# A change to a kernel

A Trainium2 kernel in Tile. Each change is traced through the code before it is run; then its result is given, and at the end why.

## The reference

~~~python
import math
import jax, jax.numpy as jnp
from jax import lax
import numpy as np
D_MODEL = 2048
BATCH = 1
SEQ = 256
DEPTH = 1
D_RNN = 2048
RNN_BLOCKS = 16
RNN_BLOCK_W = D_RNN // RNN_BLOCKS
CONV_W = 4
LRU_C = 8.0
HEAD_DIM = 128
HEADS_PER_GROUP = 8
DILATED_GROUPS = ((128, 1), (512, 4), (2048, 16))
N_GROUPS = len(DILATED_GROUPS)
N_ATTN_HEADS = N_GROUPS * HEADS_PER_GROUP
D_QKV = N_ATTN_HEADS * HEAD_DIM
D_ATTN_OUT = HEADS_PER_GROUP * HEAD_DIM
ATTN_BLOCK = 128
ROPE_THETA = 500000.0
ROT_DIM = HEAD_DIM // 4
NORM_EPS = 1e-6
SPLIT_SIZES = (D_RNN, D_RNN, D_QKV, D_QKV, D_QKV, D_ATTN_OUT, D_MODEL, D_MODEL)
D_IN_TOTAL = 2 * D_RNN + 3 * D_QKV + D_ATTN_OUT + 2 * D_MODEL
kernel_name = "hybrid_rglru_dilated_attn_block"
def rms_norm(x, g):
    xf = x.astype(jnp.float32)
    y = xf * lax.rsqrt(jnp.mean(xf * xf, axis=-1, keepdims=True) + NORM_EPS)
    return (y * g.astype(jnp.float32)).astype(x.dtype)
def split_columns(p):
    offs, acc = [], 0
    for s in SPLIT_SIZES[:-1]:
        acc += s
        offs.append(acc)
    return jnp.split(p, offs, axis=-1)
def partial_rope(t, pos):
    half = ROT_DIM // 2
    inv = jnp.exp(-math.log(ROPE_THETA) * jnp.arange(half, dtype=jnp.float32) * (2.0 / ROT_DIM))
    ang = pos.astype(jnp.float32)[:, None] * inv[None, :]
    cos = jnp.cos(ang)[None, :, None, :]
    sin = jnp.sin(ang)[None, :, None, :]
    tr = t[..., :ROT_DIM].astype(jnp.float32)
    t1, t2 = tr[..., :half], tr[..., half:]
    rot = jnp.concatenate([t1 * cos - t2 * sin, t2 * cos + t1 * sin], axis=-1)
    return jnp.concatenate([rot.astype(t.dtype), t[..., ROT_DIM:]], axis=-1)
def rg_lru(u, conv_w, conv_b, w_rg, b_rg, w_ig, b_ig, lru_lambda):
    B, S, C = u.shape
    xc = lax.conv_general_dilated(
        u, conv_w[:, None, :].astype(u.dtype), window_strides=(1,), padding=[(CONV_W - 1, 0)],
        dimension_numbers=("NWC", "WIO", "NWC"), feature_group_count=C) + conv_b
    xb = xc.reshape(B, S, RNN_BLOCKS, RNN_BLOCK_W)
    r = jax.nn.sigmoid(jnp.einsum('bsnc,ncd->bsnd', xb, w_rg).reshape(B, S, C) + b_rg)
    i = jax.nn.sigmoid(jnp.einsum('bsnc,ncd->bsnd', xb, w_ig).reshape(B, S, C) + b_ig)
    log_a = -LRU_C * r.astype(jnp.float32) * jax.nn.softplus(-lru_lambda.astype(jnp.float32))
    a = jnp.exp(log_a)
    b = jnp.sqrt(-jnp.expm1(2.0 * log_a)) * (i * xc).astype(jnp.float32)
    def combine(left, right):
        a1, b1 = left
        a2, b2 = right
        return a1 * a2, a2 * b1 + b2
    _, h = lax.associative_scan(combine, (a, b), axis=1)
    return h.astype(u.dtype)
def dilated_group_attention(q, k, v, window, dilation):
    B, S, H, D = q.shape
    L = S // dilation
    steps = window // dilation
    n_blk = -(-L // ATTN_BLOCK)
    Lp = n_blk * ATTN_BLOCK
    def to_blocks(t):
        t = t.reshape(B, L, dilation, H, D).transpose(0, 2, 1, 3, 4)
        t = jnp.pad(t, ((0, 0), (0, 0), (0, Lp - L), (0, 0), (0, 0)))
        return t.reshape(B, dilation, n_blk, ATTN_BLOCK, H, D)
    def with_prev(t):
        prev = jnp.pad(t, ((0, 0), (0, 0), (1, 0), (0, 0), (0, 0), (0, 0)))[:, :, :-1]
        return jnp.concatenate([prev, t], axis=3)
    qb = to_blocks(q).astype(jnp.float32)
    kk = with_prev(to_blocks(k)).astype(jnp.float32)
    vv = with_prev(to_blocks(v)).astype(jnp.float32)
    s = jnp.einsum('brnqhd,brnkhd->brnhqk', qb, kk) * (D ** -0.5)
    qi = jnp.arange(ATTN_BLOCK)[:, None]
    kj = jnp.arange(2 * ATTN_BLOCK)[None, :]
    dist = qi + ATTN_BLOCK - kj
    key_pos = jnp.arange(n_blk)[:, None, None] * ATTN_BLOCK + kj[None] - ATTN_BLOCK
    valid = (dist >= 0)[None] & (dist <= steps)[None] & (key_pos >= 0)
    s = jnp.where(valid[None, None, :, None], s, -1e30)
    m = jnp.max(s, axis=-1)
    p = jnp.exp(s - m[..., None])
    l = jnp.sum(p, axis=-1)
    o = jnp.einsum('brnhqk,brnkhd->brnqhd', p, vv) / jnp.swapaxes(l, -1, -2)[..., None]
    log_den = jnp.swapaxes(m + jnp.log(l), -1, -2)
    def from_blocks(t):
        rest = t.shape[4:]
        t = t.reshape((B, dilation, Lp) + rest)[:, :, :L]
        t = jnp.moveaxis(t, 1, 2)
        return t.reshape((B, S) + rest)
    return from_blocks(o), from_blocks(log_den)
def setup_inputs(seed: int = 0) -> dict:
    key = jax.random.key(seed)
    ks = jax.random.split(key, 16)
    f32 = jnp.float32
    nrm = lambda k, shape, scale: jax.random.normal(k, shape, f32) * scale
    u = jax.random.uniform(ks[8], (DEPTH, D_RNN), f32, 0.9, 0.999)
    s = u ** (1.0 / LRU_C)
    lru_lambda = jnp.log(s) - jnp.log1p(-s)
    return {
        "x": jax.random.normal(ks[0], (BATCH, SEQ, D_MODEL), f32),
        "ln_pre_g": 1.0 + nrm(ks[1], (DEPTH, D_MODEL), 0.02),
        "w_in": nrm(ks[2], (DEPTH, D_MODEL, D_IN_TOTAL), D_MODEL ** -0.5),
        "conv_w": nrm(ks[3], (DEPTH, CONV_W, D_RNN), CONV_W ** -0.5),
        "conv_b": nrm(ks[4], (DEPTH, D_RNN), 0.02),
        "w_rg": nrm(ks[5], (DEPTH, RNN_BLOCKS, RNN_BLOCK_W, RNN_BLOCK_W), RNN_BLOCK_W ** -0.5),
        "b_rg": nrm(ks[6], (DEPTH, D_RNN), 0.02),
        "w_ig": nrm(ks[7], (DEPTH, RNN_BLOCKS, RNN_BLOCK_W, RNN_BLOCK_W), RNN_BLOCK_W ** -0.5),
        "b_ig": nrm(ks[9], (DEPTH, D_RNN), 0.02),
        "lru_lambda": lru_lambda,
        "w_rnn_out": nrm(ks[10], (DEPTH, D_RNN, D_MODEL), D_RNN ** -0.5),
        "w_attn_out": nrm(ks[11], (DEPTH, D_ATTN_OUT, D_MODEL), D_ATTN_OUT ** -0.5),
        "w_o": nrm(ks[12], (DEPTH, D_MODEL, D_MODEL), D_MODEL ** -0.5),
        "ln_post_g": 1.0 + nrm(ks[13], (DEPTH, D_MODEL), 0.02),
    }
def reference(x, ln_pre_g, w_in, conv_w, conv_b, w_rg, b_rg, w_ig, b_ig, lru_lambda,
              w_rnn_out, w_attn_out, w_o, ln_post_g):
    B, S, _ = x.shape
    pos = jnp.arange(S)
    for layer in range(DEPTH):
        h = rms_norm(x, ln_pre_g[layer])
        proj = jnp.einsum('bsd,de->bse', h, w_in[layer])
        rnn_x, rnn_gate, q, k, v, attn_gate, g_rnn, g_attn = split_columns(proj)
        hr = rg_lru(rnn_x, conv_w[layer], conv_b[layer], w_rg[layer], b_rg[layer],
                    w_ig[layer], b_ig[layer], lru_lambda[layer])
        y_rnn = jnp.einsum('bsc,cd->bsd', hr * jax.nn.silu(rnn_gate), w_rnn_out[layer])
        q = partial_rope(q.reshape(B, S, N_ATTN_HEADS, HEAD_DIM), pos)
        k = partial_rope(k.reshape(B, S, N_ATTN_HEADS, HEAD_DIM), pos)
        v = v.reshape(B, S, N_ATTN_HEADS, HEAD_DIM)
        q = q.reshape(B, S, N_GROUPS, HEADS_PER_GROUP, HEAD_DIM)
        k = k.reshape(B, S, N_GROUPS, HEADS_PER_GROUP, HEAD_DIM)
        v = v.reshape(B, S, N_GROUPS, HEADS_PER_GROUP, HEAD_DIM)
        outs, dens = [], []
        for g, (window, dilation) in enumerate(DILATED_GROUPS):
            o_g, d_g = dilated_group_attention(q[:, :, g], k[:, :, g], v[:, :, g], window, dilation)
            outs.append(o_g)
            dens.append(d_g)
        alpha = jax.nn.softmax(jnp.stack(dens, axis=0), axis=0)
        o = jnp.sum(alpha[..., None] * jnp.stack(outs, axis=0), axis=0)
        o = o.reshape(B, S, D_ATTN_OUT).astype(x.dtype)
        y_attn = jnp.einsum('bsc,cd->bsd', o * jax.nn.silu(attn_gate), w_attn_out[layer])
        merged = jax.nn.sigmoid(g_rnn) * y_rnn + jax.nn.sigmoid(g_attn) * y_attn
        y = jnp.einsum('bsd,de->bse', merged, w_o[layer])
        x = x + rms_norm(y, ln_post_g[layer])
    return x
_drawn_inputs = setup_inputs
def setup_inputs(seed=0):
    import zlib
    import numpy as np
    out = dict(_drawn_inputs(seed))
    spreads = {}
    factors = {'b_rg': 8.0, 'b_ig': 8.0, 'ln_post_g': 3.925}
    for name, (base, spread) in spreads.items():
        noise = np.random.default_rng([zlib.crc32(name.encode()), seed]).standard_normal(out[name].shape)
        drawn = base * np.exp(spread * noise) if base else spread * noise
        out[name] = __import__('jax').numpy.asarray(drawn.astype(out[name].dtype))
    for name, factor in factors.items():
        out[name] = (out[name] * factor).astype(out[name].dtype)
    return out
~~~

## The kernel

This version passes the check below.

~~~python
import math
from contextlib import ExitStack
import concourse.bass as bass
import concourse.tile as tile
from concourse import mybir
from concourse._compat import with_exitstack
F32 = mybir.dt.float32
F32R = mybir.dt.float32r
AF = mybir.ActivationFunctionType
ALU = mybir.AluOpType
AX = mybir.AxisListType
P = 128
D = 2048
S = 256
NK = D // P
GRP = 512
HD = 128
NH = 8
NG = 3
ROT = 32
EPS = 1e-6
SCALE = HD ** -0.5
OFF_RX = 0
OFF_RG = 2048
OFF_Q = 4096
OFF_K = OFF_Q + 3072
OFF_V = OFF_K + 3072
OFF_AG = OFF_V + 3072
OFF_GR = OFF_AG + 1024
OFF_GA = OFF_GR + 2048
CW, CB, BR, BI, LAM, GP = 0, 4, 5, 6, 7, 8
NPAR = 9
WARM = 15
AHEAD = 3
@with_exitstack
def hybrid_block(ctx: ExitStack, tc: tile.TileContext, x, xt, par, g_post, w_in, w_rg, w_ig,
                 w_rnn_out, w_attn_out, w_o, masks, trig, out):
    nc = tc.nc
    ctx.enter_context(tc.manual_schedule(engines={mybir.EngineType.SP, mybir.EngineType.PE, mybir.EngineType.Activation, mybir.EngineType.DVE,
                                          mybir.EngineType.Pool}))
    const = ctx.enter_context(tc.tile_pool(name="const", bufs=1))
    big = ctx.enter_context(tc.tile_pool(name="big", bufs=1))
    raw = ctx.enter_context(tc.tile_pool(name="raw", bufs=3))
    spl = ctx.enter_context(tc.tile_pool(name="spl", bufs=4))
    work = ctx.enter_context(tc.tile_pool(name="work", bufs=2))
    ps_acc = ctx.enter_context(tc.tile_pool(name="ps_acc", bufs=2, space=bass.MemoryType.PSUM))
    ps_aux = ctx.enter_context(tc.tile_pool(name="ps_aux", bufs=4, space=bass.MemoryType.PSUM))
    NBIG = 28
    def bigt(name, dt=F32):
        return big.tile([P, 1024], dt, name=name, tag="big", bufs=NBIG)
    def split(src, name, eng=None):
        h, l = bigt(f"{name}h", F32R), bigt(f"{name}l", F32R)
        nc.scalar.activation(h, src, AF.Copy)
        (eng or nc.vector).tensor_tensor(l, src, h.bitcast(F32), op=ALU.subtract)
        return h, l
    def turn(dst, srcs, name):
        tr = work.tile([P, 2, 4, P], F32, name=f"tr{name}", tag="turn")
        for t in range(2):
            nc.vector.transpose(tr[:, t].rearrange("p e n -> p (e n)"), srcs[t])
        d4 = dst.rearrange("p (t b n) -> p t b n", t=2, b=4)
        for b in range(4):
            yield 1.0
            for e in range(4):
                nc.sync.dma_start(d4[e * 32:(e + 1) * 32, :, b, :], tr[b * 32:(b + 1) * 32, :, e, :])
    def split_turned(t, name):
        h, l = bigt(f"{name}h", F32R), bigt(f"{name}l", F32R)
        src, h4, l4 = (a.rearrange(f"p ({o}) -> p u c i", u=8, c=4, i=32)
                       for a, o in ((t, "u c i"), (h, "c u i"), (l, "c u i")))
        nc.scalar.activation(h4, src, AF.Copy)
        nc.vector.tensor_tensor(l4, src, h4.bitcast(F32), op=ALU.subtract)
        return h, l
    jobs = []
    now = [0]
    def tick():
        now[0] += 1
        heavy = True
        for job in list(jobs):
            if job[0] <= now[0] and (heavy or job[2]):
                heavy = heavy and job[2]
                step(job)
    def step(job):
        try:
            d = next(job[1])
            job[2] = isinstance(d, float)
            job[0] = now[0] + int(d)
        except StopIteration:
            jobs.remove(job)
    def spawn(gen):
        job = [now[0], gen, False]
        jobs.append(job)
        step(job)
    def finish_jobs():
        while jobs:
            tick()
    ones = const.tile([P, P], F32, name="ones")
    nc.gpsimd.memset(ones, 1.0)
    warm = ps_aux.tile([P, GRP], F32, name="warm", tag="aux")
    for _ in range(WARM):
        nc.tensor.matmul(warm[:, 0:P], ones, ones, start=True, stop=True)
    par_sb = const.tile([P, NPAR, NK], F32, name="par_sb")
    xh, xl = [], []
    sq = [bigt("sq0"), bigt("sq1")]
    nc.sync.dma_start(par_sb, par)
    def load_x(q, n):
        t, h, l = bigt(f"xr{q}"), bigt(f"xh{q}", F32R), bigt(f"xl{q}", F32R)
        for k0 in range(0, 4, n):
            r0 = q * 512 + k0 * P
            nc.sync.dma_start(t[:, k0 * S:(k0 + n) * S].rearrange("p (k n) -> p k n", n=S),
                              xt[r0:r0 + n * P, :].rearrange("(k p) n -> p k n", p=P))
            yield
        for k in range(4):
            s = slice(k * S, (k + 1) * S)
            gk = par_sb[:, GP, q * 4 + k:q * 4 + k + 1]
            nc.scalar.activation(h[:, s], t[:, s], AF.Copy, scale=gk)
            nc.vector.scalar_tensor_tensor(l[:, s], t[:, s], gk, h[:, s].bitcast(F32), op0=ALU.mult, op1=ALU.subtract)
            xh.append(h[:, s])
            xl.append(l[:, s])
            if k == 3:
                nc.gpsimd.tensor_tensor(sq[min(q, 1)], t, t, op=ALU.mult)
                if q:
                    nc.gpsimd.tensor_tensor(sq[0], sq[0], sq[1], op=ALU.add)
            if (k + 1) % n == 0 or n == 4:
                yield
    plan = []
    for half in range(2):
        for g in range(NG):
            c0 = g * 1024 + half * GRP
            plan += [(w_in, OFF_Q + c0, NK, f"q{g}{half}"), (w_in, OFF_K + c0, NK, f"k{g}{half}")]
        plan += [(w_in, OFF_V + g * 1024 + half * GRP, NK, f"v{g}{half}") for g in range(NG)]
        plan.append((w_in, OFF_AG + half * GRP, NK, f"ag{half}"))
    plan += [(w_in, OFF_GA + j * GRP, NK, f"ga{j}") for j in range(4)]
    for j in range(4):
        plan += [(w_in, OFF_RX + j * GRP, NK, f"rx{j}"), (w_in, OFF_RG + j * GRP, NK, f"rg{j}")]
        if j < 2:
            plan += [(w_attn_out, jj * GRP, 8, f"ao{jj}") for jj in (2 * j, 2 * j + 1)]
        elif j == 2:
            plan.append((w_in, OFF_GR, NK, "gr0"))
    plan += [(w_in, OFF_GR + j * GRP, NK, f"gr{j}") for j in range(1, 4)]
    plan += [(w_rnn_out, j * GRP, NK, f"ro{j}") for j in range(4)]
    plan += [(w_o, j * GRP, range(3), f"o{j}") for j in range(2)] + [(w_o, j * GRP, [3], f"o{j}") for j in range(2)]
    plan += [(w_o, j * GRP, NK, f"o{j}") for j in range(2, 4)]
    def raw_stream():
        first = True
        for w, col0, nk, tag in plan:
            for kq in range(nk // 4) if isinstance(nk, int) else nk:
                t = raw.tile([P, 4, GRP], F32, name=f"raw_{tag}_{kq}", tag="raw")
                n = 4 if not first else 1 if kq == 0 else 2
                xs = load_x(kq, n) if first else iter(())
                for k0 in range(0, 4, n):
                    next(xs, None)
                    r0 = (kq * 4 + k0) * P
                    nc.sync.dma_start(t[:, k0:k0 + n, :], w[r0:r0 + n * P, col0:col0 + GRP]
                                      .rearrange("(k p) n -> p k n", p=P))
                yield tag, kq * 4, n, t, xs
            first = False
    def weight_stream():
        raws, queue = raw_stream(), []
        while True:
            while len(queue) < 3:
                r = next(raws, None)
                if r is None:
                    break
                queue.append(r)
            if not queue:
                return
            tag, kk0, n, t, xs = queue[0]
            for k in range(0, 4, 2):
                h = spl.tile([P, 2, GRP], F32R, name=f"wh_{tag}_{kk0 + k}", tag="wh")
                l = spl.tile([P, 2, GRP], F32R, name=f"wl_{tag}_{kk0 + k}", tag="wl")
                m = min(n, 2)
                for i in range(0, 2, m):
                    next(xs, None)
                    src = t[:, k + i:k + i + m, :]
                    nc.scalar.activation(h[:, i:i + m, :], src, AF.Copy)
                    nc.vector.tensor_tensor(l[:, i:i + m, :], src, h[:, i:i + m, :].bitcast(F32), op=ALU.subtract)
                if k == 2:
                    queue.pop(0)
                    for r in raws:
                        queue.append(r)
                        break
                yield tag, kk0 + k, [(h[:, kk, :], l[:, kk, :]) for kk in range(2)]
    stream = weight_stream()
    ready = []
    def next_pair(tag):
        while len(ready) <= AHEAD:
            p = next(stream, None)
            if p is None:
                break
            ready.append(p)
        p = ready.pop(0)
        assert p[0] == tag
        return p[1], p[2]
    def mm_tok(acc, t, k, lh, ll, wh, wl, nk):
        ts = slice(t * P, (t + 1) * P)
        acc = acc[t] if isinstance(acc, list) else acc[:, t, :]
        nc.tensor.matmul(acc, lh[k][:, ts], wh, start=(k == 0), stop=False)
        nc.tensor.matmul(acc, lh[k][:, ts], wl, start=False, stop=False)
        nc.tensor.matmul(acc, ll[k][:, ts], wh, start=False, stop=(k == nk - 1))
    def proj_tok(lh, ll, nk, tag, acc=None, steps=None):
        if acc is None:
            acc = ps_acc.tile([P, 2, GRP], F32, name=f"acc_{tag}", tag="acc")
        for _ in range(steps or nk // 2):
            k0, pair = next_pair(tag)
            for kk, (wh, wl) in enumerate(pair):
                for t in range(2):
                    mm_tok(acc, t, k0 + kk, lh, ll, wh, wl, nk)
            tick()
        return acc
    def proj_chan(tag):
        acc = ps_acc.tile([P, 4, S], F32, name=f"acc_{tag}", tag="acc")
        for _ in range(NK // 2):
            k0, pair = next_pair(tag)
            for kk, (wh, wl) in enumerate(pair):
                k = k0 + kk
                for c in range(4):
                    cs = slice(c * P, (c + 1) * P)
                    nc.tensor.matmul(acc[:, c, :], wh[:, cs], xh[k], start=(k == 0 and c % 2 == 0),
                                     stop=False, skip_group_check=True)
                    nc.tensor.matmul(acc[:, c, :], wh[:, cs], xl[k], start=False, stop=False,
                                     skip_group_check=True)
                    nc.tensor.matmul(acc[:, c, :], wl[:, cs], xh[k], start=False, stop=(k == NK - 1),
                                     skip_group_check=True)
            tick()
        return acc
    mask_sb = const.tile([P, 2, GRP], F32, name="mask_sb")
    trig_sb = const.tile([P, 2, 2, ROT], F32, name="trig_sb")
    rstd = const.tile([P, 2], F32, name="rstd")
    rstd_bc = const.tile([P, S], F32, name="rstd_bc")
    def norm_stats(kind, acc):
        s = sq[0]
        nc.gpsimd.tensor_tensor(s[:, 0:512], s[:, 0:512], s[:, 512:1024], op=ALU.add)
        nc.gpsimd.tensor_tensor(s[:, 0:256], s[:, 0:256], s[:, 256:512], op=ALU.add)
        yield 5
        pb = ps_aux.tile([P, 512], F32, name="pb", tag="aux")
        nc.tensor.matmul(pb[:, 0:S], ones, s[:, 0:S], start=True, stop=True)
        for t in range(2):
            nc.tensor.matmul(pb[:, S + t:S + t + 1], s[:, t * P:(t + 1) * P], ones[:, 0:1], start=False, stop=True,
                             skip_group_check=True)
        for dst, src in ((rstd_bc, pb[:, 0:S]), (rstd, pb[:, S:S + 2])):
            nc.vector.tensor_scalar(dst, src, 1.0 / D, EPS, op0=ALU.mult, op1=ALU.add)
        for dst in (rstd_bc, rstd):
            nc.scalar.activation(dst, dst, AF.Sqrt)
            nc.vector.reciprocal(dst, dst)
        yield 1
        yield from qk_group(kind, 0, 0, acc)
    sp = const.tile([P, 4, NK], F32, name="sp")
    def softplus():
        lam = par_sb[:, LAM, :]
        e, z, z2, acc = (sp[:, i, :] for i in range(4))
        yield 3
        nc.vector.tensor_scalar(z, lam, -1.0, None, op0=ALU.mult)
        nc.vector.tensor_tensor(z, z, lam, op=ALU.max)
        nc.scalar.activation(e, z, AF.Exp, scale=-1.0)
        yield 1
        nc.vector.tensor_scalar(z, e, 2.0, None, op0=ALU.add)
        nc.vector.reciprocal(z, z)
        nc.vector.tensor_tensor(z, z, e, op=ALU.mult)
        nc.vector.tensor_tensor(z2, z, z, op=ALU.mult)
        nc.vector.tensor_scalar(acc, z2, 1.0 / 19, 1.0 / 17, op0=ALU.mult, op1=ALU.add)
        for n in (15, 13, 11, 9, 7, 5, 3, 1):
            nc.vector.tensor_tensor(acc, acc, z2, op=ALU.mult)
            nc.vector.tensor_scalar(acc, acc, 1.0 / n, None, op0=ALU.add)
            if n % 4 == 3:
                yield 2
        nc.vector.tensor_tensor(acc, acc, z, op=ALU.mult)
        nc.vector.tensor_scalar(e, lam, -1.0, 0.0, op0=ALU.mult, op1=ALU.max)
        nc.vector.scalar_tensor_tensor(e, acc, 2.0, e, op0=ALU.mult, op1=ALU.add)
        nc.vector.tensor_scalar(e, e, -8.0, None, op0=ALU.mult)
    def natural(ap):
        return ap.rearrange("p (l q r) -> p r q l", l=16, q=4, r=4)
    def classes(ap):
        return ap.rearrange("p (r q l) -> p r q l", l=16, q=4, r=4)
    hsv = {}
    def load_gates(j):
        gw = bigt(f"gw{j}")
        for i, w in enumerate((w_rg, w_ig)):
            nc.sync.dma_start(gw[:, i * 512:(i + 1) * 512].rearrange("p (n d) -> p n d", d=P),
                              w[j * 4:j * 4 + 4].rearrange("n c d -> c n d"))
        return gw
    def rnn_front(j, acc, gw, nsp):
        u, xc = bigt(f"u{j}"), bigt(f"xc{j}")
        for c in range(4):
            cs = slice(c * S, (c + 1) * S)
            nc.vector.tensor_tensor(natural(u[:, cs]), classes(acc[:, c, :]), classes(rstd_bc), op=ALU.mult)
        gwh, gwl = split(gw, f"gw{j}", nc.gpsimd)
        for c in range(4):
            yield 1
            n, c0 = j * 4 + c, c * S
            def pp(i):
                return par_sb[:, i, n:n + 1]
            nc.gpsimd.tensor_scalar(xc[:, c0:c0 + S], u[:, c0:c0 + S], pp(CW + 3), pp(CB), op0=ALU.mult, op1=ALU.add)
            for back in (1, 2, 3):
                nc.vector.scalar_tensor_tensor(xc[:, c0 + back:c0 + S], u[:, c0:c0 + S - back], pp(CW + 3 - back),
                                               xc[:, c0 + back:c0 + S], op0=ALU.mult, op1=ALU.add)
        yield 1
        xch, xcl = split(xc, f"xc{j}")
        yield 2
        rt, it = bigt(f"rt{j}"), bigt(f"it{j}")
        for c in range(4):
            if c:
                yield 1
            n = j * 4 + c
            cs = slice(c * S, (c + 1) * S)
            pg = ps_aux.tile([P, 2, S], F32, name=f"pg{n}", tag="aux")
            for i in range(2):
                ws = slice((i * 4 + c) * P, (i * 4 + c + 1) * P)
                nc.tensor.matmul(pg[:, i, :], gwh[:, ws], xch[:, cs], start=(i == 0), stop=False, skip_group_check=True)
                nc.tensor.matmul(pg[:, i, :], gwh[:, ws], xcl[:, cs], start=False, stop=False, skip_group_check=True)
                nc.tensor.matmul(pg[:, i, :], gwl[:, ws], xch[:, cs], start=False, stop=True, skip_group_check=True)
            nc.scalar.activation(rt[:, cs], pg[:, 0, :], AF.Sigmoid, bias=par_sb[:, BR, n:n + 1])
            nc.scalar.activation(it[:, cs], pg[:, 1, :], AF.Sigmoid, bias=par_sb[:, BI, n:n + 1])
        nc.gpsimd.tensor_tensor(it, it, xc, op=ALU.mult)
        yield 1
        a, th = bigt(f"a{j}"), bigt(f"th{j}")
        for c in range(4):
            if c == 2:
                yield 2
            n = j * 4 + c
            cs = slice(c * S, (c + 1) * S)
            nc.scalar.activation(a[:, cs], rt[:, cs], AF.Exp, scale=nsp[:, n:n + 1])
            nc.scalar.activation(th[:, cs], rt[:, cs], AF.Tanh, scale=nsp[:, n:n + 1])
        nc.gpsimd.tensor_tensor(rt, a, a, op=ALU.mult)
        yield 2
        nc.vector.scalar_tensor_tensor(th, rt, 1.0, th, op0=ALU.add, op1=ALU.mult)
        yield 1
        nc.scalar.activation(th, th, AF.Sqrt, scale=-1.0)
        yield 2
        nc.vector.tensor_tensor(it, it, th, op=ALU.mult)
        yield 1
        h = bigt(f"h{j}")
        hsv[j] = h
        for c in range(4):
            cs = slice(c * S, (c + 1) * S)
            nc.vector.tensor_tensor_scan(h[:, cs], a[:, cs], it[:, cs], 0.0, ALU.mult, ALU.add)
    rnn_h, rnn_l = {}, {}
    def rnn_back(j, acc):
        z = bigt(f"z{j}")
        z4 = z.rearrange("p (c n) -> p c n", n=S)
        nc.vector.tensor_tensor(z4, acc, rstd_bc.unsqueeze(1).to_broadcast([P, 4, S]), op=ALU.mult)
        sg = bigt(f"sg{j}")
        nc.scalar.activation(sg, z, AF.Sigmoid)
        nc.gpsimd.tensor_tensor(z, z, sg, op=ALU.mult)
        yield 2
        while j not in hsv:
            yield 1
        yield 1
        for c in range(4):
            cs = slice(c * S, (c + 1) * S)
            nc.vector.tensor_tensor(classes(z[:, cs]), classes(z[:, cs]), natural(hsv[j][:, cs]), op=ALU.mult)
        yield 1
        h, l = split(z, f"rn{j}", nc.gpsimd)
        for c in range(4):
            rnn_h[j * 4 + c] = h[:, c * S:(c + 1) * S]
            rnn_l[j * 4 + c] = l[:, c * S:(c + 1) * S]
    qkv = {}
    def qk_group(kind, g, half, acc):
        tr = bigt(f"{kind}T{g}{half}")
        hf = ROT // 2
        rs = []
        for t in range(2):
            if t:
                yield 1
            r = work.tile([P, 4, 4, 32], F32, name=f"{kind}r{g}{half}{t}", tag="rope")
            nc.scalar.activation(r.rearrange("p e h j -> p h e j"), acc[:, t, :].rearrange("p (h e j) -> p h e j", h=4, e=4),
                                 AF.Copy, scale=rstd[:, t:t + 1])
            m = work.tile([P, 2, 4, ROT], F32, name=f"{kind}m{g}{half}{t}", tag="ropem")
            rot = r[:, 0]
            cosb = trig_sb[:, t, 0, :].unsqueeze(1).to_broadcast([P, 4, ROT])
            nc.vector.tensor_tensor(m[:, 0], rot, cosb, op=ALU.mult)
            for o in range(2):
                sn = trig_sb[:, t, 1, o * hf:(o + 1) * hf].unsqueeze(1).to_broadcast([P, 4, hf])
                nc.vector.tensor_tensor(m[:, 1, :, o * hf:(o + 1) * hf], rot[:, :, (1 - o) * hf:(2 - o) * hf], sn,
                                        op=ALU.mult)
            nc.vector.tensor_tensor(rot, m[:, 0], m[:, 1], op=ALU.add)
            rs.append(r.rearrange("p e h j -> p (e h j)"))
        yield from turn(tr, rs, f"{kind}{g}{half}")
        yield 3
        if g == 0:
            qkv[kind, g, half] = tuple(a.rearrange("p (c n) -> p c n", c=4) for a in split_turned(tr, f"{kind}s{half}"))
        elif kind == "q":
            q = bigt(f"qc{g}{half}")
            nc.gpsimd.tensor_copy(q.rearrange("p (h u i) -> p u h i", h=4, u=8), tr.rearrange("p (u h i) -> p u h i", u=8, h=4))
            qkv[kind, g, half] = q.rearrange("p (h n) -> p h n", h=4)
        else:
            qkv[kind, g, half] = tr.rearrange("p (t b h i) -> p t b h i", t=2, b=4, h=4)
    def v_group(g, half, acc):
        v = bigt(f"v{g}{half}")
        v4 = v.rearrange("p (t h d) -> p t h d", t=2, d=HD)
        for t in range(2):
            nc.scalar.activation(v4[:, t].rearrange("p h d -> p (h d)"), acc[:, t, :], AF.Copy,
                                 scale=rstd[:, t:t + 1])
        qkv["v", g, half] = v4
    sgate = {}
    def attn_gate(half, acc):
        z = bigt(f"agz{half}")
        sg = bigt(f"ags{half}")
        z3, s3 = (a.rearrange("p (t n) -> p t n", n=GRP) for a in (z, sg))
        for t in range(2):
            nc.scalar.activation(z3[:, t], acc[:, t, :], AF.Copy, scale=rstd[:, t:t + 1])
            nc.scalar.activation(s3[:, t], acc[:, t, :], AF.Sigmoid, scale=rstd[:, t:t + 1])
        nc.vector.tensor_tensor(z, z, sg, op=ALU.mult)
        sgate[half] = z3
    prob, rden = {}, {}
    def scores(half, hh):
        h = half * 4 + hh
        rden[h] = const.tile([P, 2, 4], F32, name=f"rd{h}")
        (qh, ql), (kh, kl) = qkv["q", 0, half], qkv["k", 0, half]
        exs = []
        for t in range(2):
            if t:
                yield 1
            ts = slice(t * P, (t + 1) * P)
            st = rden[h][:, t]
            ss = ps_aux.tile([P, GRP], F32, name=f"ss{h}{t}", tag="aux")
            nc.tensor.matmul(ss[:, :S], qh[:, hh, ts], kh[:, hh, :], start=True, stop=False)
            nc.tensor.matmul(ss[:, :S], qh[:, hh, ts], kl[:, hh, :], start=False, stop=False)
            nc.tensor.matmul(ss[:, :S], ql[:, hh, ts], kh[:, hh, :], start=False, stop=True)
            for g in (1, 2):
                nc.tensor.matmul(ss[:, (g + 1) * P:(g + 2) * P], qkv["q", g, half][:, hh, ts],
                                 qkv["k", g, half][:, t, :, hh, :], start=True, stop=True)
            sm = work.tile([P, GRP], F32, name=f"sm{h}{t}", tag="sm")
            nc.vector.tensor_tensor_reduce(out=sm, in0=ss, in1=mask_sb[:, t], scale=1.0, scalar=-3e38, op0=ALU.add,
                                           op1=ALU.max, accum_out=st[:, 0:1])
            nc.vector.tensor_scalar(st[:, 1:2], st[:, 0:1], -SCALE, None, op0=ALU.mult)
            ex = work.tile([P, GRP], F32, name=f"ex{h}{t}", tag="ex")
            nc.scalar.activation(ex.rearrange("p (e c j) -> p c e j", e=4, c=4),
                                 sm.rearrange("p (c e j) -> p c e j", c=4, e=4),
                                 AF.Exp, bias=st[:, 1:2], scale=SCALE, accum_out=st[:, 2:3])
            exs.append(ex)
        yield 1
        nc.vector.reciprocal(rden[h][:, :, 3:4], rden[h][:, :, 2:3])
        pt = bigt(f"pt{h}")
        yield from turn(pt, exs, f"p{h}")
        yield 3
        prob[h] = bigt(f"pr{h}").rearrange("p (t c n) -> p t c n", t=2, c=4)
        for t in range(2):
            nc.gpsimd.tensor_copy(prob[h][:, t].rearrange("p c (b i) -> p b c i", b=4),
                                  pt[:, t * GRP:(t + 1) * GRP].rearrange("p (b c i) -> p b c i", b=4, c=4))
    aoh, aol = {}, {}
    og = {}
    def weighted(half, hh):
        h = half * 4 + hh
        if hh == 0:
            og[half] = [work.tile([P, 4, 4, 32], F32, name=f"og{half}{t}", tag="og") for t in range(2)]
        oo = ps_aux.tile([P, GRP], F32, name=f"oo{h}", tag="aux")
        for t in range(2):
            ts = slice(t * P, (t + 1) * P)
            for c, (g, kt) in enumerate(((0, 0), (0, 1), (1, t), (2, t))):
                nc.tensor.matmul(oo[:, ts], prob[h][:, t, c, :], qkv["v", g, half][:, kt, hh, :],
                                 start=(c == 0 and t == 0), stop=(c == 3), skip_group_check=True)
        for t in range(2):
            ts = slice(t * P, (t + 1) * P)
            nc.vector.scalar_tensor_tensor(og[half][t][:, :, hh, :], oo[:, ts].rearrange("p (e j) -> p e j", e=4),
                                           rden[h][:, t, 3:4],
                                           sgate[half][:, t, hh * HD:(hh + 1) * HD].rearrange("p (e j) -> p e j", e=4),
                                           op0=ALU.mult, op1=ALU.mult)
        if hh == 3:
            yield 1
            ot = bigt(f"ot{half}")
            yield from turn(ot, [o.rearrange("p e h j -> p (e h j)") for o in og[half]], f"o{half}")
            yield 3
            h, l = split_turned(ot, f"at{half}")
            for c in range(4):
                aoh[half * 4 + c], aol[half * 4 + c] = (a[:, c * S:(c + 1) * S] for a in (h, l))
    def after(n, gen):
        yield n
        yield from gen
    for half in range(2):
        for g in range(NG):
            if half == 0 and g == 0:
                spawn(norm_stats("q", proj_tok(xh, xl, NK, "q00")))
                nc.sync.dma_start(trig_sb, trig)
                nc.sync.dma_start(mask_sb, masks)
                spawn(qk_group("k", g, half, proj_tok(xh, xl, NK, "k00")))
            else:
                spawn(qk_group("q", g, half, proj_tok(xh, xl, NK, f"q{g}{half}")))
                spawn(qk_group("k", g, half, proj_tok(xh, xl, NK, f"k{g}{half}")))
        for hh in range(4):
            spawn(after(9, scores(half, hh)))
        for g in range(NG):
            v_group(g, half, proj_tok(xh, xl, NK, f"v{g}{half}"))
        attn_gate(half, proj_tok(xh, xl, NK, f"ag{half}"))
        for hh in range(4):
            spawn(after(2, weighted(half, hh)))
    def gate(j, nm):
        acc = proj_tok(xh, xl, NK, f"{nm}{j}")
        s = bigt(f"{nm}{j}").rearrange("p (t n) -> p t n", n=GRP)
        for t in range(2):
            nc.scalar.activation(s[:, t], acc[:, t, :], AF.Sigmoid, scale=rstd[:, t:t + 1])
        return s
    nsp = sp[:, 0, :]
    spawn(after(2, softplus()))
    ya = [gate(j, "ga") for j in range(4)]
    finish_jobs()
    def y_attn(j):
        acc = proj_tok(aoh, aol, 8, f"ao{j}")
        for t in range(2):
            nc.vector.tensor_tensor(ya[j][:, t], acc[:, t, :], ya[j][:, t], op=ALU.mult)
    gr = []
    for j in range(4):
        gw = load_gates(j)
        spawn(rnn_front(j, proj_chan(f"rx{j}"), gw, nsp))
        spawn(rnn_back(j, proj_chan(f"rg{j}")))
        if j < 2:
            y_attn(2 * j)
            y_attn(2 * j + 1)
        elif j == 2:
            gr.append(gate(0, "gr"))
    for j in range(1, 4):
        gr.append(gate(j, "gr"))
    finish_jobs()
    mh, ml = {}, {}
    def merge(j, acc):
        m3, mt, ms = gr[j], bigt(f"mt{j}"), []
        for t in range(2):
            if t:
                yield 1
            nc.vector.tensor_tensor(m3[:, t], acc[:, t, :], m3[:, t], op=ALU.mult)
            m = work.tile([P, GRP], F32, name=f"m{j}{t}", tag="ex")
            nc.vector.tensor_tensor(m.rearrange("p (e c j) -> p c e j", e=4, c=4), *(
                a[:, t].rearrange("p (c e j) -> p c e j", c=4, e=4) for a in (m3, ya[j])), op=ALU.add)
            ms.append(m)
        yield from turn(mt, ms, f"m{j}")
        yield 3
        h, l = split_turned(mt, f"m{j}")
        for c in range(4):
            mh[j * 4 + c], ml[j * 4 + c] = (a[:, c * S:(c + 1) * S] for a in (h, l))
    gp = [bigt(f"gp{i}") for i in range(2)]
    xres = [[bigt(f"xres{t}{i}") for i in range(2)] for t in range(2)]
    def load_last():
        for i in range(2):
            nc.sync.dma_start(gp[i], g_post[i * 1024:(i + 1) * 1024].partition_broadcast(P))
            yield 5
        for t in range(2):
            for i in range(2):
                nc.sync.dma_start(xres[t][i], x[t * P:(t + 1) * P, i * 1024:(i + 1) * 1024])
                yield 4
    for j in range(4):
        spawn(merge(j, proj_tok(rnn_h, rnn_l, NK, f"ro{j}")))
    spawn(after(2, load_last()))
    y = [[bigt(f"y{t}{i}") for i in range(2)] for t in range(2)]
    fin = const.tile([P, 2, 8], F32, name="fin")
    eps = const.tile([P, 1], F32, name="eps")
    nc.gpsimd.memset(eps, EPS)
    def square(j, t, acc):
        s2 = work.tile([P, GRP], F32, name=f"sq{j}{t}", tag="sm")
        nc.scalar.activation(s2, acc, AF.Square, accum_out=fin[:, t, j:j + 1])
    def gain(j, t, acc):
        cs = slice((j % 2) * GRP, (j % 2 + 1) * GRP)
        nc.vector.tensor_tensor(y[t][j // 2][:, cs], acc, gp[j // 2][:, cs], op=ALU.mult)
    def last(t, acc):
        f = fin[:, t]
        square(3, t, acc)
        nc.vector.tensor_scalar(f[:, 5:6], f[:, 3:4], f[:, 4:5], 1.0 / D, op0=ALU.add, op1=ALU.mult)
        nc.scalar.activation(f[:, 6:7], f[:, 5:6], AF.Sqrt, bias=eps)
        gain(3, t, acc)
        nc.vector.reciprocal(f[:, 7:8], f[:, 6:7])
        for j in (1, 0, 2, 3):
            cs = slice((j % 2) * GRP, (j % 2 + 1) * GRP)
            yj, xj = y[t][j // 2][:, cs], xres[t][j // 2][:, cs]
            if j == 0:
                nc.scalar.activation(yj, yj, AF.Copy, scale=f[:, 7:8])
                nc.gpsimd.tensor_tensor(yj, yj, xj, op=ALU.add)
            else:
                nc.vector.scalar_tensor_tensor(yj, yj, f[:, 7:8], xj, op0=ALU.mult, op1=ALU.add)
        for j in (1, 2, 0, 3):
            cs = slice((j % 2) * GRP, (j % 2 + 1) * GRP)
            nc.sync.dma_start(out[t * P:(t + 1) * P, j * GRP:(j + 1) * GRP], y[t][j // 2][:, cs])
    accs = [proj_tok(mh, ml, NK, f"o{j}", steps=6) for j in range(2)]
    for j in range(3):
        acc = proj_tok(mh, ml, NK, f"o{j}", *((accs[j], 2) if j < 2 else ()))
        for t in range(2):
            square(j, t, acc[:, t, :])
            gain(j, t, acc[:, t, :])
    finish_jobs()
    for t in range(2):
        nc.vector.tensor_reduce(fin[:, t, 4:5], fin[:, t, 0:3], axis=AX.X, op=ALU.add)
    acc = [ps_aux.tile([P, GRP], F32, name=f"acc_o3{t}", tag="aux") for t in range(2)]
    held = []
    for i in range(NK // 2):
        k0, pair = next_pair("o3")
        if i < NK // 4:
            for kk, (wh, wl) in enumerate(pair):
                for t in range(2):
                    mm_tok(acc, t, k0 + kk, mh, ml, wh, wl, NK)
        else:
            held.append((k0, pair))
    for t in range(2):
        for k0, pair in held:
            for kk, (wh, wl) in enumerate(pair):
                mm_tok(acc, t, k0 + kk, mh, ml, wh, wl, NK)
        last(t, acc[t])
_INS = ["x", "xt", "par", "g_post", "w_in", "w_rg", "w_ig", "w_rnn_out", "w_attn_out", "w_o", "masks", "trig"]
def _constants():
    import numpy as np
    n = np.arange(S)
    tok = (n // 64) + 4 * ((n % 64) // 16) + 16 * (n % 16)
    masks = np.full((2, P, GRP), -1e30, np.float32)
    for t in range(2):
        q = tok[t * P:(t + 1) * P][:, None]
        own = tok[t * P:(t + 1) * P][None, :]
        d0 = q - tok[None, :]
        d1 = q - own
        masks[t, :, :S][(d0 >= 0) & (d0 <= 128)] = 0.0
        masks[t, :, S:S + P][(d1 >= 0) & (d1 % 4 == 0) & (d1 <= 512)] = 0.0
        masks[t, :, S + P:][(d1 >= 0) & (d1 % 16 == 0) & (d1 <= 2048)] = 0.0
    half = ROT // 2
    inv = np.exp(np.float32(-math.log(500000.0)) * np.arange(half, dtype=np.float32) * np.float32(2.0 / ROT))
    ang = tok.astype(np.float32)[:, None] * inv[None, :].astype(np.float32)
    cos, sin = np.cos(ang), np.sin(ang)
    trig = np.stack([np.concatenate([cos, cos], 1), np.concatenate([-sin, sin], 1)], 1).astype(np.float32)
    trig = trig.reshape(2, P, 2, ROT).transpose(1, 0, 2, 3)
    return np.ascontiguousarray(masks.transpose(1, 0, 2)), np.ascontiguousarray(trig)
def kernel(x, ln_pre_g, w_in, conv_w, conv_b, w_rg, b_rg, w_ig, b_ig, lru_lambda,
           w_rnn_out, w_attn_out, w_o, ln_post_g):
    import numpy as np
    import concourse.bacc as bacc
    from concourse.bass_utils import run_bass_kernel_spmd as run
    x = np.asarray(x)
    xp = np.ascontiguousarray(x[0].reshape(16, 4, 4, D).transpose(2, 1, 0, 3).reshape(S, D))
    rows = [np.asarray(conv_w)[0], np.asarray(conv_b), np.asarray(b_rg), np.asarray(b_ig),
            np.asarray(lru_lambda), np.asarray(ln_pre_g)]
    par = np.concatenate(rows, 0).reshape(NPAR, NK, P).transpose(2, 0, 1)
    masks, trig = _constants()
    given = {
        "x": xp, "xt": xp.T, "par": par, "g_post": np.asarray(ln_post_g)[0], "w_in": np.asarray(w_in)[0],
        "w_rg": np.asarray(w_rg)[0], "w_ig": np.asarray(w_ig)[0], "w_rnn_out": np.asarray(w_rnn_out)[0],
        "w_attn_out": np.asarray(w_attn_out)[0], "w_o": np.asarray(w_o)[0], "masks": masks, "trig": trig,
    }
    nc = bacc.Bacc("TRN2", target_bir_lowering=False, num_devices=1)
    arrays, args = {}, []
    for name in _INS:
        a = np.ascontiguousarray(given[name])
        arrays[f"in_{name}_dram"] = a
        args.append(nc.dram_tensor(f"in_{name}_dram", a.shape, mybir.dt.from_np(a.dtype), kind="ExternalInput").ap())
    args.append(nc.dram_tensor("out_0_dram", (S, D), F32, kind="ExternalOutput").ap())
    with tile.TileContext(nc, schedule_with_timeline_sim=True) as tc:
        hybrid_block(tc, *args)
    r = run(nc, [arrays], core_ids=[0])
    got = r.results[0]["out_0_dram"]
    return np.ascontiguousarray(got.reshape(4, 4, 16, D).transpose(2, 1, 0, 3)).reshape(1, S, D)
~~~

## The check

Each version is built for the chip and then run in the instruction-level simulator with its race detector on. The run must end, and the outputs must be finite and agree with the reference within bounds. A version can fail by a data race, a semaphore race, a deadlock, NaN or inf, wrong values, a read of memory that it has not written, or a refusal by the build. The simulator fills memory that was never written with NaN and refuses most reads of bytes that still belong to an earlier tile. Tile gives a tile its slot at its first write; tiles of one tag take their slots in the order in which the code first writes them, while other ready work may be reordered; a deadlock over slots is found when the kernel is built. The race detector takes semaphore waits and drains, with what follows from them, as order. Queue order serves between TensorE's matmuls and transposes, except in the row-tile case below; on another engine it does not order a compute instruction's write after an earlier compute instruction's read, whatever the distance. It also counts as data races, when nothing orders them, two engines on one PSUM bank and 32-partition quadrant, reads included; two matmuls from different row tiles of one tiling mode into one bank and quadrant; and two Pool instructions in which different Q7 cores both read or both write the same 16 partitions, the cores being counted from each operand's start partition. A wait on an engine's compute instruction covers its earlier compute instructions. Most reads of SBUF or PSUM bytes last written under another tensor's name are refused, padding included.

## Change 1, to the kernel above

~~~diff
--- before.py
+++ after.py
@@ -30,7 +30,7 @@
 OFF_GA = OFF_GR + 2048
 CW, CB, BR, BI, LAM, GP = 0, 4, 5, 6, 7, 8
 NPAR = 9
-WARM = 15
+WARM = 12
 AHEAD = 3
 @with_exitstack
 def hybrid_block(ctx: ExitStack, tc: tile.TileContext, x, xt, par, g_post, w_in, w_rg, w_ig,
@@ -94,15 +94,18 @@
             tick()
     ones = const.tile([P, P], F32, name="ones")
     nc.gpsimd.memset(ones, 1.0)
+    first = const.tile([P, 1], F32, name="first")
+    nc.scalar.activation(first, ones[:, 0:1], AF.Copy)
     warm = ps_aux.tile([P, GRP], F32, name="warm", tag="aux")
     for _ in range(WARM):
         nc.tensor.matmul(warm[:, 0:P], ones, ones, start=True, stop=True)
     par_sb = const.tile([P, NPAR, NK], F32, name="par_sb")
     xh, xl = [], []
     sq = [bigt("sq0"), bigt("sq1")]
-    nc.sync.dma_start(par_sb, par)
     def load_x(q, n):
         t, h, l = bigt(f"xr{q}"), bigt(f"xh{q}", F32R), bigt(f"xl{q}", F32R)
+        if q == 0:
+            nc.sync.dma_start(par_sb, par)
         for k0 in range(0, 4, n):
             r0 = q * 512 + k0 * P
             nc.sync.dma_start(t[:, k0 * S:(k0 + n) * S].rearrange("p (k n) -> p k n", n=S),
@@ -147,10 +150,13 @@
                 n = 4 if not first else 1 if kq == 0 else 2
                 xs = load_x(kq, n) if first else iter(())
                 for k0 in range(0, 4, n):
-                    next(xs, None)
+                    if n > 1:
+                        next(xs, None)
                     r0 = (kq * 4 + k0) * P
                     nc.sync.dma_start(t[:, k0:k0 + n, :], w[r0:r0 + n * P, col0:col0 + GRP]
                                       .rearrange("(k p) n -> p k n", p=P))
+                    if n == 1:
+                        next(xs)
                 yield tag, kq * 4, n, t, xs
             first = False
     def weight_stream():
@@ -169,10 +175,13 @@
                 l = spl.tile([P, 2, GRP], F32R, name=f"wl_{tag}_{kk0 + k}", tag="wl")
                 m = min(n, 2)
                 for i in range(0, 2, m):
-                    next(xs, None)
+                    if m == 2:
+                        next(xs, None)
                     src = t[:, k + i:k + i + m, :]
                     nc.scalar.activation(h[:, i:i + m, :], src, AF.Copy)
                     nc.vector.tensor_tensor(l[:, i:i + m, :], src, h[:, i:i + m, :].bitcast(F32), op=ALU.subtract)
+                    if m == 1:
+                        next(xs)
                 if k == 2:
                     queue.pop(0)
                     for r in raws:
@@ -374,7 +383,7 @@
             nc.vector.tensor_tensor(rot, m[:, 0], m[:, 1], op=ALU.add)
             rs.append(r.rearrange("p e h j -> p (e h j)"))
         yield from turn(tr, rs, f"{kind}{g}{half}")
-        yield 3
+        yield 5
         if g == 0:
             qkv[kind, g, half] = tuple(a.rearrange("p (c n) -> p c n", c=4) for a in split_turned(tr, f"{kind}s{half}"))
         elif kind == "q":
@@ -403,6 +412,8 @@
     prob, rden = {}, {}
     def scores(half, hh):
         h = half * 4 + hh
+        while ("k", 2, half) not in qkv or ("q", 2, half) not in qkv:
+            yield 1
         rden[h] = const.tile([P, 2, 4], F32, name=f"rd{h}")
         (qh, ql), (kh, kl) = qkv["q", 0, half], qkv["k", 0, half]
         exs = []
@@ -476,7 +487,7 @@
                 spawn(qk_group("q", g, half, proj_tok(xh, xl, NK, f"q{g}{half}")))
                 spawn(qk_group("k", g, half, proj_tok(xh, xl, NK, f"k{g}{half}")))
         for hh in range(4):
-            spawn(after(9, scores(half, hh)))
+            spawn(after(3, scores(half, hh)))
         for g in range(NG):
             v_group(g, half, proj_tok(xh, xl, NK, f"v{g}{half}"))
         attn_gate(half, proj_tok(xh, xl, NK, f"ag{half}"))
@@ -540,8 +551,6 @@
     spawn(after(2, load_last()))
     y = [[bigt(f"y{t}{i}") for i in range(2)] for t in range(2)]
     fin = const.tile([P, 2, 8], F32, name="fin")
-    eps = const.tile([P, 1], F32, name="eps")
-    nc.gpsimd.memset(eps, EPS)
     def square(j, t, acc):
         s2 = work.tile([P, GRP], F32, name=f"sq{j}{t}", tag="sm")
         nc.scalar.activation(s2, acc, AF.Square, accum_out=fin[:, t, j:j + 1])
@@ -551,21 +560,22 @@
     def last(t, acc):
         f = fin[:, t]
         square(3, t, acc)
-        nc.vector.tensor_scalar(f[:, 5:6], f[:, 3:4], f[:, 4:5], 1.0 / D, op0=ALU.add, op1=ALU.mult)
-        nc.scalar.activation(f[:, 6:7], f[:, 5:6], AF.Sqrt, bias=eps)
-        gain(3, t, acc)
-        nc.vector.reciprocal(f[:, 7:8], f[:, 6:7])
-        for j in (1, 0, 2, 3):
-            cs = slice((j % 2) * GRP, (j % 2 + 1) * GRP)
+        nc.scalar.activation(f[:, 5:6], f[:, 3:4], AF.Sqrt, bias=f[:, 4:5], scale=1.0 / D)
+        nc.vector.reciprocal(f[:, 6:7], f[:, 5:6])
+        hw = GRP // 2
+        for j, c0, c1 in ((1, 0, hw), (1, hw, GRP), (0, 0, GRP), (2, 0, GRP), (3, 0, GRP)):
+            if j == 3:
+                gain(3, t, acc)
+            cs = slice((j % 2) * GRP + c0, (j % 2) * GRP + c1)
             yj, xj = y[t][j // 2][:, cs], xres[t][j // 2][:, cs]
             if j == 0:
-                nc.scalar.activation(yj, yj, AF.Copy, scale=f[:, 7:8])
+                nc.scalar.activation(yj, yj, AF.Copy, scale=f[:, 6:7])
                 nc.gpsimd.tensor_tensor(yj, yj, xj, op=ALU.add)
             else:
-                nc.vector.scalar_tensor_tensor(yj, yj, f[:, 7:8], xj, op0=ALU.mult, op1=ALU.add)
-        for j in (1, 2, 0, 3):
-            cs = slice((j % 2) * GRP, (j % 2 + 1) * GRP)
-            nc.sync.dma_start(out[t * P:(t + 1) * P, j * GRP:(j + 1) * GRP], y[t][j // 2][:, cs])
+                nc.vector.scalar_tensor_tensor(yj, yj, f[:, 6:7], xj, op0=ALU.mult, op1=ALU.add)
+        for j, c0, c1 in ((1, 0, hw), (1, hw, GRP), (2, 0, GRP), (0, 0, GRP), (3, 0, GRP)):
+            cs = slice((j % 2) * GRP + c0, (j % 2) * GRP + c1)
+            nc.sync.dma_start(out[t * P:(t + 1) * P, j * GRP + c0:j * GRP + c1], y[t][j // 2][:, cs])
     accs = [proj_tok(mh, ml, NK, f"o{j}", steps=6) for j in range(2)]
     for j in range(3):
         acc = proj_tok(mh, ml, NK, f"o{j}", *((accs[j], 2) if j < 2 else ()))
~~~

### Trace

1. The diff, in order.
 - `WARM` goes from 15 to 12: fewer warm matmuls into `warm` (tag "aux").
 - New const tile `first` [128,1], written by ScalarE from `ones[:, 0:1]`.
 - The `par` DMA moves into `load_x` for q == 0.
 - `raw_stream` and `weight_stream` change when the `xs` generator advances for n == 1 and m == 1.
 - `qk_group`: `yield 3` becomes `yield 5`.
 - `scores`: new wait loop on `qkv`; spawn delay goes from 9 to 3.
 - `eps` tile and its memset go.
 - `last`: new scale/bias form of the Sqrt, reciprocal moved to column 6, `gain(3)` moved, piece 1 split in two halves of 256 columns, output DMAs split to match.

2. Warm-up and `first`. `ones` is fully written by `nc.gpsimd.memset(ones, 1.0)` before both readers, and Tile tracks that dependency. `first` is an SBUF fp32 output from an SBUF fp32 input, and nothing reads it. `warm` is never read, and each of its matmuls has `start=True`. Closed.

3. Does the `xs` generator still advance the right number of times for quarter 0? With n = 1, `load_x` yields 4 times in the DMA loop and 4 times in the split loop ((k+1) % 1 == 0).
 - `raw_stream` calls `next(xs)` at k0 = 0,1,2,3, each after its weight DMA. The first call allocates `xr0`, issues the `par` DMA and the x DMA for k = 0. The fourth issues k = 3.
 - `weight_stream` has m = 1, i = 0,1 for k = 0 and k = 2, so four more calls. Call 5 appends `xh[0]`, and call 8 does k = 3 with the square.
 - The total is 8 calls against 8 yields, so the bare `next(xs)` never raises StopIteration. The pair yielded for k = 0 leaves with `xh[0]` and `xh[1]` appended, which `mm_tok` indexes.

4. Quarters 1 to 3 use n = 2: two calls in `raw_stream`, under `if n > 1`, and two in `weight_stream`, under `if m == 2`. That is 2 + 2 against 2 + 2 yields, as before. Later weights have `iter(())` with n = 4 and m = 2, so `next(xs, None)` is harmless. `par_sb` is written before `gk` reads it, in program order, so Tile orders the DMA against ScalarE and VectorE. Closed.

5. Can `scores` run with a missing `qkv` key, or can `weighted` run before `prob[h]` exists? Let T be the tick count when k2 of a half is spawned.
 - k2 does t = 0 at T and t = 1 at T+1, then stops at the first `yield 1.0`. DMA rounds come at T+2 to T+5, then `yield 5`, and the key is set at T+10. q2, spawned 8 ticks earlier, sets its key near T+2, and the g = 0 and 1 keys come earlier still.
 - `scores` for hh = 0 wakes at T+3 and spins with `yield 1`. That int yield uses the heavy place, but the k2 job stands earlier in `jobs`, so it is served first and is not starved.
 - hh = 0 passes the loop at T+11, does t = 1 at T+12, and at T+13 reaches a float yield, letting hh = 1 start in the same tick. Starts are two ticks apart: 11, 13, 15, 17. The last does its reciprocal at T+19, DMAs at T+20 to T+23, and `prob` at T+26.
 - `weighted` is spawned after three v groups and the gate, 4 × 8 = 32 ticks later, and waits 2: T+34. `prob[h]` is set eight ticks before. Closed.

6. Do the later releases overfill the 28 "big" slots and deadlock? In half 1 near T+26 the live set is about 8 (`xh`, `xl`), 4 (q0 and k0 splits), 4 (g = 1, 2), 3 (v), 2 (`aoh`/`aol` splits), 4 `pr`, 1 `pt`: 26. The q and k tiles are read for the last time by T+18 in issue order, so the later `agz` and `ags` tiles find slots. The two extra ticks hold a `tr` slightly longer, at a time when no `pr` exists. No cycle appears.

7. `last`, the order of accesses. `gain(3)` now writes `y[t][1][:, 512:1024]` in the j == 3 trip, immediately before the slice is scaled and added; the output DMA follows. The halves 0:256 and 256:512 of piece 1 cover the piece, with equal widths on `y`, `xres` and `out`. ScalarE `square(3)` and VectorE `gain` read one PSUM bank, and Tile orders same-bank accesses of two engines. `f[:, 4:5]` is written by `tensor_reduce` before the loop. As operands the [128,1] fp32 bias and immediate scale are legal. `eps` has no other reader: `norm_stats` passes `EPS` as an immediate. No race.

8. `last`, the arithmetic. The Trainium skill's ScalarE page gives ACTIVATE as func(scale · in + bias): the scale multiplies only the input. The new line is `nc.scalar.activation(f[:, 5:6], f[:, 3:4], AF.Sqrt, bias=f[:, 4:5], scale=1.0 / D)`, so it yields sqrt(f3/2048 + f4). Is f4 already a mean plus EPS? Its only writer is `nc.vector.tensor_reduce(fin[:, t, 4:5], fin[:, t, 0:3], axis=AX.X, op=ALU.add)`, which no hunk touches. Its inputs are the `accum_out` values of `AF.Square` in `square`, with no scale, and no hunk touches those either. So f4 is the raw sum over 1536 columns.

9. Numbers. With mean square m of y per row, f3 ≈ 512 m and f4 ≈ 1536 m. The old path gave sqrt((512 m + 1536 m)/2048 + 1e-6) ≈ sqrt(m). The new path gives sqrt(0.25 m + 1536 m) ≈ 39.2 sqrt(m). `f[:, 6:7]` is then 39 times too small, and it scales every y piece in both t trips. The reference adds a normalised y times `ln_post_g`, about 3.925 in size; the kernel would add about 0.1 of that size. The result is finite (the root's argument is positive), and the output is nearly x alone.

10. Weighing. The stream, scheduling and slot changes close by count. The fault in step 8 is certain on every schedule and touches every output element, with nothing before it to stop the build or the run. The forecast is finite but wrong values.

Verdict before the run: it gives wrong values (chance of passing: 3 in 100).

### Result

The version gave wrong values.

~~~text
output 0 (1, 256, 2048): relative error 9.445e-01 (under 2e-2 is asked for); farthest at (0, 235, 563): -0.5559081435203552 for -19.182113647460938
~~~

## Trying a fix

Step 8 found it: `f[:, 4:5]` enters the Sqrt as an unscaled sum. Step 9's factor of 39 fits relative error 9.445e-01 and -0.5559 for -19.1821. The repair must make that bias the sum times 1.0 / D plus EPS, beside its only writer, off `last`'s chain.

~~~diff
--- before.py
+++ after.py
@@ -586,4 +586,5 @@
     for t in range(2):
         nc.vector.tensor_reduce(fin[:, t, 4:5], fin[:, t, 0:3], axis=AX.X, op=ALU.add)
+        nc.vector.tensor_scalar(fin[:, t, 4:5], fin[:, t, 4:5], 1.0 / D, EPS, op0=ALU.mult, op1=ALU.add)
     acc = [ps_aux.tile([P, GRP], F32, name=f"acc_o3{t}", tag="aux") for t in range(2)]
     held = []
~~~

The bias becomes f4/2048 + 1e-6, so the root is that of the full mean square plus EPS, as before the change. The new instruction works in place on one column, as `softplus` does, and Tile orders it after the reduction and before the Sqrt. No tile is added. With y scaled 39 times too small, about 0.944 relative error is expected from this fault alone, so a second value fault is unlikely. Chance of passing: 96 in 100.

The patched version passed the check.

The pass bears out the cause: with the sum scaled and EPS added, the outputs agree within the bounds. It does not test the two parts apart, and the patched version was not run on a chip. The patch cures the fault and keeps every hunk of the change. It adds two small VectorE instructions, one per `t`, before the last matmuls. The same line could stand in `last` before the Sqrt, inside its chain. The stream, delay and split hunks passed only together, so none is proven alone.

## Why change 1 failed

The rule is the one from the Trainium skill's ScalarE page in step 8: an activation's scale never reaches its bias.

Before the change the raw sum in column 4 was safe: a `tensor_scalar` added columns 3 and 4 first and multiplied the total by `1.0 / D`, and the `eps` tile was the bias. A chip computing the changed formula would give wrong values too (not run).

The trace in hindsight. The forecast was right; step 8 decided it.

Step 5, "letting hh = 1 start in the same tick", is false: `heavy = heavy and job[2]` is taken before `step(job)`, so that step uses up the tick's one heavy place. Starts are T+11, 14, 17 and 21, and the last `prob` comes at T+31, not "T+26". The margin before T+34 is three ticks, not "eight"; it still closes.

Step 6, "by T+18" and "4 `pr`" at T+26, inherits this: the last scores matmuls, which read q and k, are issued at T+22, and three `pr` are set at T+26. The eight q and k tiles are then past their last read in issue order, so the count of 26 is too high; the error is on the safe side.

Step 9, "about 0.1 of that size", is false: 1/39.2 is 0.026 of it, 0.1 in absolute size.

The pass of the patched version, which keeps the scheduling edits, settles their doubts for the simulator.

To carry over. When a separate multiply and add are folded into an activation's scale and bias, check that the bias operand already carries every factor and added term that the separate instructions gave it, since the scale multiplies only the input.
